# A change to a kernel

A Trainium2 kernel in Tile for eight cores. Each change is traced through the code before it is run; then its result is given, and at the end why.

## The inputs

From the reference program:

~~~python
D_MODEL = 1024
BATCH = 1
SEQ = 512
DEPTH = 1
MEM_LEN = 256
MOBA_HEADS = 8
MOBA_HEAD_DIM = 64
MOBA_BLOCK = 256
MOBA_TOPK = 3
FOX_HEADS = 8
FOX_HEAD_DIM = 64
MEM_HEADS = 4
MEM_HEAD_DIM = 128
Q_BLOCK = 128
ROPE_THETA = 500000.0
ROPE_FRACTION_DIV = 4
N_BRANCHES = 3
D_FF = ((-((-8 * D_MODEL) // 3)) + 255) // 256 * 256
NORM_EPS = 1e-6
MOBA_WIDTH = MOBA_HEADS * MOBA_HEAD_DIM
FOX_WIDTH = FOX_HEADS * FOX_HEAD_DIM
MEM_WIDTH = MEM_HEADS * MEM_HEAD_DIM
IN_SIZES = (MOBA_WIDTH,) * 3 + (FOX_WIDTH,) * 3 + (FOX_HEADS, MEM_WIDTH) + (D_MODEL,) * N_BRANCHES
D_IN = sum(IN_SIZES)
kernel_name = "hybrid_moba_fox_memory_layer"
_drawn_inputs = setup_float32
def setup_float32(seed: int = 0) -> dict:
    key = jax.random.key(0)
    ks = jax.random.split(key, 24)
    L = DEPTH
    def normal(k, shape, scale):
        return jax.random.normal(k, shape, jnp.float32) * scale
    def gain(k, shape):
        return 1.0 + 0.1 * jax.random.normal(k, shape, jnp.float32)
    return {
        "x": normal(ks[0], (BATCH, SEQ, D_MODEL), 1.0),
        "mem": normal(ks[1], (BATCH, MEM_LEN, D_MODEL), 1.0),
        "g_mix": gain(ks[2], (L, D_MODEL)),
        "w_in": normal(ks[3], (L, D_MODEL, D_IN), D_MODEL ** -0.5),
        "b_forget": 4.0 + 0.5 * jax.random.normal(ks[4], (L, FOX_HEADS), jnp.float32),
        "g_q_moba": gain(ks[5], (L, MOBA_HEAD_DIM)),
        "g_k_moba": gain(ks[6], (L, MOBA_HEAD_DIM)),
        "g_q_fox": gain(ks[7], (L, FOX_HEAD_DIM)),
        "g_k_fox": gain(ks[8], (L, FOX_HEAD_DIM)),
        "g_q_mem": gain(ks[9], (L, MEM_HEAD_DIM)),
        "g_k_mem": gain(ks[10], (L, MEM_HEAD_DIM)),
        "g_mem": gain(ks[11], (L, D_MODEL)),
        "w_mem_kv": normal(ks[12], (L, D_MODEL, 2 * MEM_WIDTH), D_MODEL ** -0.5),
        "w_br_moba": normal(ks[13], (L, MOBA_WIDTH, D_MODEL), MOBA_WIDTH ** -0.5),
        "w_br_fox": normal(ks[14], (L, FOX_WIDTH, D_MODEL), FOX_WIDTH ** -0.5),
        "w_br_mem": normal(ks[15], (L, MEM_WIDTH, D_MODEL), MEM_WIDTH ** -0.5),
        "w_out": normal(ks[16], (L, D_MODEL, D_MODEL), D_MODEL ** -0.5),
        "g_ffn": gain(ks[17], (L, D_MODEL)),
        "w_gate": normal(ks[18], (L, D_MODEL, D_FF), D_MODEL ** -0.5),
        "w_up": normal(ks[19], (L, D_MODEL, D_FF), D_MODEL ** -0.5),
        "w_down": normal(ks[20], (L, D_FF, D_MODEL), D_FF ** -0.5),
    }
def setup_float32(seed=0):
    import zlib
    import numpy as np
    out = dict(_drawn_inputs(seed))
    spreads = {}
    factors = {'g_q_moba': 5.983,
     'g_k_moba': 5.891,
     'g_q_fox': 4.584,
     'g_k_fox': 4.977,
     'g_q_mem': 8.0,
     'g_k_mem': 8.0,
     'g_mem': 6.234}
    for name, (base, spread) in spreads.items():
        noise = np.random.default_rng([zlib.crc32(name.encode()), seed]).standard_normal(out[name].shape)
        drawn = base * np.exp(spread * noise) if base else spread * noise
        out[name] = jnp.asarray(drawn.astype(out[name].dtype))
    for name, factor in factors.items():
        out[name] = (out[name] * factor).astype(out[name].dtype)
    return out
def setup_inputs():
    return {k: jnp.asarray(v).astype(jnp.bfloat16) for k, v in setup_float32(0).items()}
~~~

## The kernel

This version passes the check below. Parts that the changes do not touch are left out, as marked.

~~~python
from contextlib import ExitStack
import ml_dtypes
import numpy as np
from concourse import mybir, bass
bf = mybir.dt.bfloat16
f32 = mybir.dt.float32
AF = mybir.ActivationFunctionType
OP = mybir.AluOpType
AX = mybir.AxisListType
G = [list(range(8))]
ALL = ("core_a", "core_b", "hbm")
EPS = 1e-6
def input_shard_spec():
    return {
        "w_br_moba": (None, None, ALL),
        "w_br_fox": (None, None, ALL),
        "w_br_mem": (None, None, ALL),
        "w_out": (None, None, ALL),
        "w_gate": (None, None, ALL),
        "w_up": (None, None, ALL),
        "w_down": (None, ALL, None),
    }
def kernel(tc, ins, outs):
    _body(tc, ins, outs)
def _body(tc, ins, outs):
    nc = tc.nc
    V, S, P, T = nc.vector, nc.scalar, nc.gpsimd, nc.tensor
    x, mem, w = ins["x"], ins["mem"], ins["w_in"]
    out = outs[0]
    S.preload_act_table_set("natural_log_exp_and_others")
    def after(a, *bs):
        for b in bs:
            tc.add_manual_dep(a.ins, b.ins.name, mybir.DependencyInfo(mybir.DependencyClass.NoSync, mybir.DependencyReason.DATA),
                              reason="engine order")
    ii = np.arange(128)
    cb = np.zeros((128, 5, 128), np.float32)
    cb[:, 0] = np.eye(128)
    cb[:, 1] = (ii[:, None] <= ii[None, :]) * -1.0
    cb[:, 2] = -1.0
    cb[:, 3] = (ii[None, :] > ii[:, None]) * -1e30
    cb[:, 4] = 2 * np.eye(128)
    inv = 1.0 / (500000.0 ** (np.arange(8) * 2.0 / 16))
    ang = (np.arange(512)[:, None] * inv[None, :])
    cf = np.zeros((128, 2, 4, 16), np.float32)
    for t in range(4):
        a = ang[t * 128:(t + 1) * 128]
        cf[:, 0, t] = np.concatenate([np.cos(a), np.cos(a)], 1)
        cf[:, 1, t] = np.concatenate([np.sin(a), -np.sin(a)], 1)
    cbd = nc.inline_tensor(cb.reshape(128, 640).astype(ml_dtypes.bfloat16))
    cfd = nc.inline_tensor(cf.reshape(128, 128))
    es = ExitStack()
    sb = es.enter_context(tc.sbuf_pool(name="sb", bufs=1))
    wk = es.enter_context(tc.sbuf_pool(name="wk", bufs=2))
    w1 = es.enter_context(tc.sbuf_pool(name="w1", bufs=1))
    banks = [es.enter_context(tc.psum_pool(name=f"bank{i}", bufs=1)) for i in range(8)]
    def bank(i, shape, dt=f32):
        return banks[i].tile(shape, dt, name=f"b{i}", tag="b")
    yall = [sb.tile([128, 8, 256], bf, name=f"yall{c}") for c in range(2)]
    ycall = sb.tile([128, 8, 256], bf, name="ycall")
    mall = [sb.tile([128, 8, 128], bf, name=f"ma{c}") for c in range(4)]
    x2all = [sb.tile([128, 8, 128], bf, name=f"xa{c}") for c in range(4)]
    drs = [sb.tile([128, 8, 128], bf, name=f"dr{rt}") for rt in range(4)]
    fas = [sb.tile([128, 8, 128], bf, name=f"fa{rt}") for rt in range(4)]
    kvall = sb.tile([128, 8, 384], bf, name="kvall")
    every = [kvall, *yall, *yall, drs[3], fas[3], ycall, *mall, *x2all, *drs, *fas]
    cc = es.enter_context(tc.collective(replica_groups=G, shared_outs=[e[:] for e in every], sems=len(every)))
    left = list(cc.sems)
    def bcast(dst, src, pat, kind="repeat"):
        r = left.pop(0)
        inc = cc.remote_dma_broadcast_einops(dst, src, remote_sem=r, **{kind: pat})
        cc.wait_inc(r, inc, acquire=[dst])
    idt = sb.tile([128, 128], bf, name="idt")
    S.dma_start(out=idt[:], in_=cbd[:, 0:128])
    cbt = sb.tile([128, 4, 128], bf, name="cbt")
    idb, tri, triones, msk, id2 = idt[:], cbt[:, 0, :], cbt[:, 0:2, :], cbt[:, 2, :], cbt[:, 3, :]
    m1 = cbt[:, 1, :]
    xs = [sb.tile([128, 1024], bf, name=f"xs{t}") for t in range(4)]
    ms = sb.tile([128, 1024], bf, name="ms")
    wq = [sb.tile([128, 8, 194 - 2 * b], bf, name=f"wq{b}") for b in range(2)]
    V.memset(wq[0][:, :, 193:194], 0.0)
    wmk = sb.tile([128, 8, 128], bf, name="wmk")
    wmv = sb.tile([128, 8, 128], bf, name="wmv")
    wc = sb.tile([128, 8, 128], bf, name="wc")
    def cols(src, o, n):
        return src[0, :, bass.ds(o, n)].rearrange("(k p) c -> p k c", p=128)
    def load_x(t):
        nc.sync.dma_start(out=xs[t][:], in_=x[0, 128 * t:128 * t + 128, :])
    load_x(0)
    load_x(1)
    load_x(2)
    pid = nc.sync.partition_id()
    pidv = nc.vector.partition_id()
    h2 = pid // 2
    for b in range(2):
        if b == 1:
            nc.sync.dma_start(out=wq[0][:, :, 192:193], in_=cols(w, pid + 3072, 1))
        for j in range(3):
            nc.sync.dma_start(out=wq[1 - b][:, :, j * 64:j * 64 + 64],
                              in_=cols(w, pid * 64 + (b * 3 + j) * 512, 64))
    bfo = sb.tile([128, 1], bf, name="bfo")
    nc.sync.dma_start(out=bfo[:], in_=ins["b_forget"][0:1, bass.ds(pid, 1)].to_broadcast([128, 1]))
    cft = sb.tile([128, 2, 4, 16], f32, name="cft")
    nc.sync.dma_start(out=cft[:].rearrange("p a b c -> p (a b c)"), in_=cfd[:, :])
    grope = sb.tile([128, 2, 16], bf, name="grope")
    nc.sync.dma_start(out=grope[:, 0, :], in_=ins["g_q_moba"][0:1, 0:16].to_broadcast([128, 16]))
    nc.sync.dma_start(out=grope[:, 1, :], in_=ins["g_k_moba"][0:1, 0:16].to_broadcast([128, 16]))
    nc.sync.dma_start(out=wmk[:], in_=cols(ins["w_mem_kv"], h2 * 128, 128))
    load_x(3)
    nc.sync.dma_start(out=ms[:], in_=mem[0, bass.ds((pid % 2) * 128, 128), :])
    nc.sync.dma_start(out=wc[:], in_=cols(w, h2 * 128 + 3080, 128))
    nc.sync.dma_start(out=cbt[:].rearrange("p a b -> p (a b)"), in_=cbd[:, 128:640])
    gmemb = sb.tile([128, 2, 128], bf, name="gmemb")
    nc.sync.dma_start(out=gmemb[:, 0, :], in_=ins["g_q_mem"][0:1, :].to_broadcast([128, 128]))
    nc.sync.dma_start(out=gmemb[:, 1, :], in_=ins["g_k_mem"][0:1, :].to_broadcast([128, 128]))
    nc.sync.dma_start(out=wmv[:], in_=cols(ins["w_mem_kv"], h2 * 128 + 512, 128))
    grA = sb.tile([16, 128], bf, name="grA")
    S.dma_start(out=grA[0:8, :], in_=ins["g_mix"][0].rearrange("(k p) -> k p", p=128))
    S.dma_start(out=grA[8:16, :], in_=ins["g_mem"][0].rearrange("(k p) -> k p", p=128))
    grB = sb.tile([10, 128], bf, name="grB")
    P.dma_start(out=grB[0:1, 64:128], in_=ins["g_q_moba"][0:1, :])
    P.dma_start(out=grB[0:1, 0:64], in_=ins["g_q_fox"][0:1, :])
    P.dma_start(out=grB[1:2, 64:128], in_=ins["g_k_moba"][0:1, :])
    P.dma_start(out=grB[1:2, 0:64], in_=ins["g_k_fox"][0:1, :])
    P.dma_start(out=grB[2:10, :], in_=ins["g_ffn"][0].rearrange("(k p) -> k p", p=128))
    wg = sb.tile([128, 8, 384], bf, name="wg")
    for b in range(3):
        nc.sync.dma_start(out=wg[:, :, b * 128:b * 128 + 128],
                          in_=w[0, :, bass.ds(pid * 128 + 3592 + 1024 * b, 128)].rearrange("(k p) c -> p k c", p=128))
    wbr = sb.tile([128, 8, 128], bf, name="wbr")
    wbc = sb.tile([128, 4, 128], bf, name="wbc")
    xoT = sb.tile([128, 4, 128], bf, name="xoT")
    wo = sb.tile([128, 8, 128], bf, name="wo")
    wgu = sb.tile([128, 2, 8, 352], bf, name="wgu")
    wdn = sb.tile([128, 3, 1024], bf, name="wdn")
    def load_late():
        nc.sync.dma_start(out=wgu[:, 0], in_=ins["w_gate"][0].rearrange("(k p) c -> p k c", p=128))
        nc.sync.dma_start(out=wbr[64:128], in_=ins["w_br_moba"][0].rearrange("(r d) c -> d r c", d=64))
        nc.sync.dma_start(out=wbr[0:64], in_=ins["w_br_fox"][0].rearrange("(r d) c -> d r c", d=64))
        nc.sync.dma_start(out=wbc[:], in_=ins["w_br_mem"][0].rearrange("(r d) c -> d r c", d=128))
        nc.sync.dma_start(out=wo[:], in_=ins["w_out"][0].rearrange("(r d) c -> d r c", d=128))
    def load_up():
        nc.sync.dma_start(out=wgu[:, 1], in_=ins["w_up"][0].rearrange("(k p) c -> p k c", p=128))
    def load_wdn():
        nc.sync.dma_start(out=wdn[:, 0:2, :], in_=ins["w_down"][0, 0:256, :].rearrange("(k p) c -> p k c", p=128))
        nc.sync.dma_start(out=wdn[0:96, 2, :], in_=ins["w_down"][0, 256:352, :])
    with tc.manual_schedule():
        wz = sb.tile([128, 512], bf, name="wz")
        V.memset(wz[:], 0.0)
        ones = sb.tile([128, 1], bf, name="ones")
        V.memset(ones[:], 1.0)
        sel = sb.tile([33, 128], bf, name="sel")
        V.memset(sel[:], 0.0)
        V.memset(sel[0:1, :], 1.0)
        V.memset(sel[32:33, :], 1.0)
        cka = sb.tile([33, 512], bf, name="cka")
        V.memset(cka[:], 0.0)
        halfp = sb.tile([128, 1], f32, name="halfp")
        V.memset(halfp[:], -0.5)
        epst = sb.tile([128, 1], f32, name="epst")
        V.memset(epst[:], EPS)
        one1 = sb.tile([128, 1], f32, name="one1")
        V.memset(one1[:], 1.0)
        def warm(n):
            d = bank(7, [128, 512])
            for _ in range(n):
                T.matmul(d[:], lhsT=wz[:, 0:128], rhs=wz[:], start=True, stop=True)
        own = sb.tile([128, 1], bf, name="own")
        V.tensor_copy(own[:], wz[:, bass.ds(pidv % 2, 1)])
        warm(6)
        gT = sb.tile([128, 26], f32, name="gT")
        gqk = sb.tile([128, 128], f32, name="gqk")
        ropeC = sb.tile([128, 4, 2, 16], f32, name="ropeC")
        ropeS = sb.tile([128, 4, 2, 16], f32, name="ropeS")
        gqc = sb.tile([128, 1], f32, name="gqc")
        gkc = sb.tile([128, 1], f32, name="gkc")
        stat = sb.tile([128, 8, 3], f32, name="stat")
        xT = sb.tile([128, 4, 8, 128], bf, name="xT")
        mT = sb.tile([128, 1, 8, 128], bf, name="mT")
        def stats(i, src):
            sq = w1.tile([128, 1024], bf, name="sqj")
            S.activation(sq[:], src, AF.Square, accum_out=stat[:, i, 0:1])
        def rstat_eps(i, n):
            V.tensor_scalar(stat[:, i:i + n, 2], stat[:, i:i + n, 0], EPS / 1024, EPS * EPS, OP.mult, OP.add)
        def rstat(i, n, eps=True):
            if eps:
                rstat_eps(i, n)
            S.activation(stat[:, i:i + n, 1], stat[:, i:i + n, 0], AF.Ln, bias=epst[:], scale=1.0 / 1024)
            S.activation(stat[:, i:i + n, 1], stat[:, i:i + n, 1], AF.Exp, scale=-0.5)
        tps = {}
        fillers = []
        def gap():
            if fillers:
                fillers.pop(0)()
        def transp(key, src, b):
            tps[key] = tp = bank(b, [128, 8, 128], bf)
            for k in range(8):
                T.transpose(tp[:, k, :], src[:, k * 128:k * 128 + 128], idb)
        qT = [sb.tile([128, 2, 128], bf, name=f"qT{t}") for t in range(2)]
        kT = sb.tile([128, 4, 128], bf, name="kT")
        vv = [sb.tile([128, 2, 64], bf, name=f"vv{t}") for t in range(4)]
        lfh = sb.tile([128, 4], bf, name="lfh")
        lfl = sb.tile([128, 4], bf, name="lfl")
        ymf = [sb.tile([128, 256], bf, name=f"ymf{c}") for c in range(2)]
        def heads(pj):
            return pj[:, 0:512].rearrange("p (b c) -> p b c", b=2)
        class Pair:
            def __init__(self, p):
                self.p = p
                self.pj = [None, None]
            def proj(self, i, b):
                if self.pj[i] is None:
                    self.pj[i] = bank(2 * self.p + i, [128, 512])
                n = 193 - b
                for k in range(8):
                    T.matmul(self.pj[i][:, 256 * b:256 * b + n], lhsT=xT[:, 2 * self.p + i, k, :], rhs=wq[b][:, k, 0:n],
                             start=(k == 0), stop=(k == 7))
            def norm_sq(self, i):
                if i == 0:
                    self.sq = w1.tile([128, 2, 4, 64], f32, name="sqq")
                S.activation(self.sq[:, i].rearrange("p (b s) d -> p b (s d)", b=2), heads(self.pj[i])[:, :, 0:128], AF.Square)
            def norm_ss(self):
                p, pj = self.p, self.pj
                ps = slice(2 * p, 2 * p + 2)
                ss = wk.tile([128, 2, 4], f32, name="ss")
                V.tensor_reduce(ss[:].rearrange("p t a -> p (t a)"), self.sq[:].rearrange("p t a d -> p (t a) d"), axis=AX.X, op=OP.add)
                gap()
                V.scalar_tensor_tensor(ss[:], ss[:], 1.0 / 64, stat[:, ps, 2].unsqueeze(2).to_broadcast([128, 2, 4]), OP.mult, OP.add)
                self.sc = wk.tile([128, 2, 4], f32, name="sc")
                S.activation(self.sc[:], ss[:], AF.Ln)
                S.activation(self.sc[:], self.sc[:], AF.Exp, scale=-0.5)
            def forget(self, mid=None):
                p, pj = self.p, self.pj
                ps = slice(2 * p, 2 * p + 2)
                self.z = wk.tile([128, 2], f32, name="z")
                self.fa = wk.tile([128, 2], f32, name="fa")
                for i in range(2):
                    V.scalar_tensor_tensor(self.z[:, i:i + 1], pj[i][:, 192:193], stat[:, 2 * p + i, 1:2], bfo[:], OP.mult, OP.add)
                if mid is not None:
                    mid()
                gap()
                V.scalar_tensor_tensor(self.fa[:], self.z[:], -1.0, self.z[:], OP.mult, OP.min)
                S.activation(self.fa[:], self.fa[:], AF.Exp)
                S.activation(self.fa[:], self.fa[:], AF.Ln, bias=one1[:])
            def scale(self):
                p, pj, sc = self.p, self.pj, self.sc
                self.qk = qk = wk.tile([128, 2, 2, 2, 64], bf, name="qk")
# ... lines 247 to 250 left out
                ra = w1.tile([128, 2, 2, 2, 16], f32, name="ra")
# ... lines 252 to 258 left out
            def lf(self):
                p, fa, z = self.p, self.fa, self.z
                V.scalar_tensor_tensor(fa[:], z[:], 0.0, fa[:], OP.min, OP.subtract)
                gap()
                V.tensor_copy(lfh[:, 2 * p:2 * p + 2], fa[:])
                gap()
                V.tensor_tensor(lfl[:, 2 * p:2 * p + 2], fa[:], lfh[:, 2 * p:2 * p + 2], OP.subtract)
            def vals(self):
                for i in range(2):
                    S.activation(vv[2 * self.p + i][:], heads(self.pj[i])[:, :, 128:192], AF.Copy, scale=stat[:, 2 * self.p + i, 1:2])
            def turn(self, bk, bq):
                p, qk = self.p, self.qk
                tk, tq = bank(bk, [128, 2, 128], bf), bank(bq, [128, 2, 128], bf)
                for s, d in ((1, tk), (0, tq)):
                    for i in range(2):
                        T.transpose(d[:, i, :], qk[:, i, s].rearrange("p b d -> p (b d)"), idb)
                V.tensor_scalar(kT[:, 2 * p:2 * p + 2, :], tk[:], gkc[:], None, OP.mult)
                S.activation(qT[p][:], tq[:], AF.Copy, scale=gqc[:])
            def cums(self, b):
                p = self.p
                self.ck = ck = bank(b, [33, 2, 128])
                for i, (rhs, dst) in enumerate(((triones, ck[:]), (tri, ck[:, 1, :]))):
                    for l in (lfh, lfl):
                        T.matmul(dst, lhsT=l[:, 2 * p + i:2 * p + i + 1].to_broadcast([128, 33]), rhs=rhs,
                                 start=(i == 0 and l is lfh), stop=(i == 1 and l is lfl))
            def cums_hi(self):
                p, ck = self.p, self.ck
                c0 = slice(256 * p, 256 * p + 256)
                self.ckf = ckf = ck[:].rearrange("p a b -> p (a b)")
                self.tb = tb = wk.tile([33, 256], bf, name="tb")
                if p == 0:
                    S.copy(tb[32:33], ckf[32:33])
                    S.copy(cka[0:1, c0], ckf[0:1])
                else:
                    S.activation(tb[32:33], ckf[32:33], AF.Identity, bias=cbase[32:33])
                    S.activation(cka[0:1, c0], ckf[0:1], AF.Identity, bias=cbase[0:1])
            def cums_lo(self):
                c0 = slice(256 * self.p, 256 * self.p + 256)
                if self.p == 0:
                    V.tensor_tensor(cka[32:33, c0], self.ckf[32:33], self.tb[32:33], OP.subtract)
                    V.tensor_copy(cbase[:], self.ckf[:, 255:256])
                else:
                    V.scalar_tensor_tensor(cka[32:33, c0], self.ckf[32:33], cbase[32:33], self.tb[32:33], OP.add, OP.subtract)
        cbase = sb.tile([33, 1], f32, name="cbase")
        class Attn:
            def __init__(self, t, *bs, pr=None):
                self.t, self.n, self.bs = t, 128 * (t + 1), bs
                self.nm = w1.tile([128, 2], f32, name=f"nm{t}")
                self.rs = w1.tile([128, 2], f32, name=f"rs{t}")
                self.pr = sb.tile([128, 2, 128 * (t + 1)], bf, name=f"pr{t}") if pr is None else pr
                self.s = [None, None]
            def scores(self, part=False):
                t, n = self.t, self.n
                self.s = [bank(b, [128, n])[:] for b in self.bs]
                for h in (1, 0):
                    T.matmul(self.s[h], lhsT=qT[t // 2][h * 64:h * 64 + 64, t % 2, :],
                             rhs=kT[h * 64:h * 64 + 64, 0:t + 1, :].rearrange("p a b -> p (a b)"), start=True, stop=False)
                for h in (1, 0):
                    T.matmul(self.s[h][:, n - 128:n], lhsT=idb, rhs=msk, start=False, stop=(h == 1))
                if not part:
                    self.scores_b()
            def scores_b(self):
                T.matmul(self.s[0], lhsT=sel[:], rhs=cka[:, 0:self.n], start=False, stop=True)
            def top(self, hs=(1, 0)):
                for h in hs:
                    V.tensor_reduce(self.nm[:, h:h + 1], self.s[h], axis=AX.X, op=OP.max, negate=True)
            def exp(self, hs=(1, 0)):
                for h in hs:
                    S.activation(self.pr[:, h, :], self.s[h], AF.Exp, bias=self.nm[:, h:h + 1], accum_out=self.rs[:, h:h + 1])
            def inv(self):
                self.ri = sb.tile([128, 2], f32, name=f"ri{self.t}")
                V.reciprocal(self.ri[:], self.rs[:])
            def diag(self, E):
                self.dg = sb.tile([128, 2, 128], bf, name=f"dg{self.t}")
                for h in (1, 0):
                    if E is S:
                        S.activation(self.dg[:, h, :], idb, AF.Copy, scale=self.ri[:, h:h + 1])
                    else:
                        V.tensor_scalar(self.dg[:, h, :], idb, self.ri[:, h:h + 1], None, OP.mult)
            def turn(self, *bs):
                t = self.t
                self.pt = [None, None]
                if len(bs) == 1:
                    self.one = bank(bs[0], [128, 2, t + 1, 128])
                    self.pt = [self.one[:, 0], self.one[:, 1]]
                else:
                    self.one = None
                    self.pt = [bank(b, [128, t + 1, 128])[:] for b in bs]
                for h in (1, 0):
                    for j in range(t + 1):
                        T.matmul(self.pt[h][:, j, :], lhsT=self.pr[:, h, j * 128:j * 128 + 128], rhs=self.dg[:, h, :], start=True, stop=True)
            def evac(self, act=True):
                p = sb.tile([128, 2, self.t + 1, 128], bf, name=f"ptb{self.t}")
                self.pts = [p[:, 0], p[:, 1]]
                if self.one is not None:
                    (S.copy if act else V.tensor_copy)(p[:], self.one[:])
                else:
                    q = sb.tile([128, self.t + 1, 128], bf, name=f"pta{self.t}")
                    self.pts[1] = q[:]
                    (S.copy if act else V.tensor_copy)(q[:], self.pt[1])
                    S.copy(p[:, 0], self.pt[0])
            def pv(self, b):
                t = self.t
                self.y = y = bank(b, [128, 128])
                for h in (1, 0):
                    for j in range(t + 1):
                        T.matmul(y[h * 64:h * 64 + 64, :], lhsT=vv[j][:, h, :], rhs=self.pts[h][:, j], start=(j == 0), stop=(j == t))
            def done(self):
                t = self.t
                ts = slice((t % 2) * 128, (t % 2) * 128 + 128)
                V.tensor_copy(ymf[t // 2][:, ts], self.y[:])
                bcast(yall[t // 2][:, :, ts], ymf[t // 2][:, ts], "R p f -> S p R f")
        wkl = sb.tile([128, 8, 128], bf, name="wkl")
        wcl = sb.tile([128, 8, 128], bf, name="wcl")
        wkh = sb.tile([128, 8, 128], bf, name="wkh")
        wch = sb.tile([128, 8, 128], bf, name="wch")
        xhT = sb.tile([128, 2, 8, 128], bf, name="xhT")
        ftmp = [sb.tile([128, 8, 128], f32, name=f"ftmp{i}") for i in range(2)]
        def fold1(src, go, tmp):
            P.tensor_tensor(tmp[:], src[:], gT[:, go:go + 8].unsqueeze(2).to_broadcast([128, 8, 128]), OP.mult)
        def fold2(tmp, hi, lo):
            for ks in (slice(0, 4), slice(4, 8)):
                P.tensor_tensor(lo[:, ks], tmp[:, ks], hi[:, ks], OP.subtract)
        hv = pidv % 2
        kv = sb.tile([128, 384], bf, name="kv")
        kown = sb.tile([128, 2, 384], bf, name="kown")
        yc = sb.tile([128, 256], bf, name="yc")
        class Mem:
            def __init__(self):
                self.pj = {}
                self.kl = sb.tile([128, 2, 128], bf, name="kl")
                self.hi, self.lo = [sb.tile([128, 2, 128], bf, name=f"hl{n}") for n in "ab"]
            def proj(self, g, b, i, lo, ks=range(8)):
                if (g, i) not in self.pj:
                    if g == 0:
                        self.kvb = bank(b, [128, 2, 128])
                    self.pj[g, i] = bank(b, [128, 128])[:] if g else self.kvb[:, 0]
                src, hl = ((mT, (wkh, wkl)), (xhT, (wch, wcl)))[g]
                for k in ks:
                    T.matmul(self.pj[g, i], lhsT=src[:, i, k, :], rhs=hl[lo][:, k, :], start=(k == 0 and not lo), stop=(k == 7 and lo == 1))
            def projv(self, b):
                self.pvv = self.kvb[:, 1]
                for k in range(8):
                    T.matmul(self.pvv, lhsT=mT[:, 0, k, :], rhs=wmv[:, k, :], start=(k == 0), stop=(k == 7))
            def vals(self):
                S.activation(kv[:, 256:384], self.pvv, AF.Copy, scale=self.ksc[:, 1:2])
            def knorm_sq(self):
                self.ksq = w1.tile([128, 128], f32, name="ksq")
                self.kss = w1.tile([128, 2], f32, name="kss")
                S.activation(self.ksq[:], self.pj[0, 0], AF.Square, accum_out=self.kss[:, 0:1])
            def knorm_eps(self):
                rstat_eps(4, 1)
                V.tensor_scalar(self.kss[:, 1:2], stat[:, 4, 0:1], 1.0 / 1024, EPS, OP.mult, OP.add)
            def knorm(self):
                V.scalar_tensor_tensor(self.kss[:, 0:1], self.kss[:, 0:1], 1.0 / 128, stat[:, 4, 2:3], OP.mult, OP.add)
                self.ksc = w1.tile([128, 2], f32, name="ksc")
                S.activation(self.ksc[:], self.kss[:], AF.Ln)
                S.activation(self.ksc[:], self.ksc[:], AF.Exp, scale=-0.5)
            def kfin(self):
                kf = self.ksq
                V.scalar_tensor_tensor(self.kl[:, 0], self.pj[0, 0], self.ksc[:, 0:1], gqk[:], OP.mult, OP.mult)
                V.scalar_tensor_tensor(kf[:], self.pj[0, 0], self.ksc[:, 0:1], gqk[:], OP.mult, OP.mult)
                gap()
                V.tensor_tensor(self.kl[:, 1], kf[:], self.kl[:, 0], OP.subtract)
            def kturn(self, b):
                self.ktt = bank(b, [128, 2, 128], bf)
                for j in range(2):
                    T.transpose(self.ktt[:, j], self.kl[:, j], idb)
            def kevac(self):
                V.tensor_copy(kv[:, 0:256].rearrange("p (a b) -> p a b", a=2), self.ktt[:])
                bcast(kvall[:], kv[:], "R p f -> S p R f")
            def kget(self):
                V.tensor_copy(kown[:], kvall[:, bass.ds((pidv // 2) * 2, 2), :])
            def norm_sq(self):
                self.ss = w1.tile([128, 2], f32, name="ssm")
                for i in range(2):
                    sq = w1.tile([128, 128], f32, name="sqm")
                    S.activation(sq[:], self.pj[1, i], AF.Square, accum_out=self.ss[:, i:i + 1])
            def norm_ss(self):
                ss = self.ss
                V.scalar_tensor_tensor(ss[:], ss[:], 1.0 / 128, stat[:, 5:7, 2], OP.mult, OP.add)
                self.sc = w1.tile([128, 2], f32, name="scm")
                S.activation(self.sc[:], ss[:], AF.Ln)
                S.activation(self.sc[:], self.sc[:], AF.Exp, scale=-0.5)
            def high(self):
                for i in range(2):
                    S.copy(self.hi[:, i], self.pj[1, i])
            def low(self):
                for i in range(2):
                    V.tensor_tensor(self.lo[:, i], self.pj[1, i], self.hi[:, i], OP.subtract)
            def turn(self, b):
                self.tt = bank(b, [128, 2, 2, 128], bf)
                for j, s_ in enumerate((self.hi, self.lo)):
                    for i in range(2):
                        T.transpose(self.tt[:, j, i, :], s_[:, i, :], idb)
            def evac(self):
                t2 = sb.tile([128, 2, 2, 128], bf, name="hlt")
                V.tensor_copy(t2[:], self.tt[:])
                self.qh, self.ql = t2[:, 0], t2[:, 1]
            def scores(self, b, t):
                if t == 0:
                    self.s = [None, None]
                    self.mx, self.nm, self.rs = [w1.tile([128, 2], f32, name=f"{n}m") for n in ("mx", "nm", "rs")]
                    self.pr = w1.tile([128, 2, 256], bf, name="prm")
                self.s[t] = s = bank(b, [128, 256])
                for n, (q, k) in enumerate(((self.qh, 0), (self.qh, 1), (self.ql, 0))):
                    T.matmul(s[:], lhsT=q[:, t, :], rhs=kown[:, :, k * 128:k * 128 + 128], start=(n == 0), stop=(n == 2))
            def top(self, t):
                V.tensor_reduce(self.mx[:, t:t + 1], self.s[t][:], axis=AX.X, op=OP.max)
            def neg(self, t):
                V.scalar_tensor_tensor(self.nm[:, t:t + 1], self.mx[:, t:t + 1], -1.0, self.sc[:, t:t + 1], OP.mult, OP.mult)
            def exp(self, t):
                S.activation(self.pr[:, t], self.s[t][:], AF.Exp, bias=self.nm[:, t:t + 1], scale=self.sc[:, t:t + 1],
                             accum_out=self.rs[:, t:t + 1])
            def diag(self):
                ri = wk.tile([128, 2], f32, name="ri")
                V.reciprocal(ri[:], self.rs[:])
                gap()
                self.dg = w1.tile([128, 2, 128], bf, name="dgm")
                for t in range(2):
                    V.tensor_scalar(self.dg[:, t, :], idb, ri[:, t:t + 1], None, OP.mult)
            def pturn(self, b):
                self.pt = pt = bank(b, [128, 2, 256])
                for t in range(2):
                    for j in range(2):
                        T.matmul(pt[:, j, t * 128:t * 128 + 128], lhsT=self.pr[:, t, j * 128:j * 128 + 128], rhs=self.dg[:, t, :],
                                 start=True, stop=True)
            def pevac(self):
                self.pts = w1.tile([128, 2, 256], bf, name="ptsm")
                V.tensor_copy(self.pts[:], self.pt[:])
            def out(self, b):
                self.y = y = bank(b, [128, 256])
                for j in range(2):
                    T.matmul(y[:], lhsT=kown[:, j, 256:384], rhs=self.pts[:, j, :], start=(j == 0), stop=(j == 1))
        rb = sb.tile([128, 4], bf, name="rb")
        rbc = sb.tile([128, 512], f32, name="rbc")
        th = [sb.tile([128, 3, 256], bf, name=f"th{c}") for c in range(2)]
        gas = {}
        def rows_r(b):
            rbp = bank(b, [128, 512])
            for t in range(4):
                T.matmul(rbp[:, t * 128:t * 128 + 128], lhsT=rb[:, t:t + 1].to_broadcast([128, 128]), rhs=idb, start=True, stop=True)
            return lambda: S.copy(rbc[:], rbp[:])
        def fold_wg(b):
            P.tensor_tensor(wg[:, :, b * 128:b * 128 + 128], wg[:, :, b * 128:b * 128 + 128],
                            gT[:, 0:8].unsqueeze(2).to_broadcast([128, 8, 128]), OP.mult)
        def fold_wgu(i):
            for k in (0, 4):
                P.tensor_tensor(wgu[:, i, k:k + 4, :], wgu[:, i, k:k + 4, :],
                                gT[:, 18 + k:22 + k].unsqueeze(2).to_broadcast([128, 4, 352]), OP.mult)
        pefill = []
        complete = set()
        def pgap(n=1):
            for _ in range(n):
                if pefill:
                    pefill.pop(0)()
        def gate(b, c, bk):
            def mm(k):
                if k == 0:
                    gas[b, c] = bk[:, b % 2 if b < 2 else c]
                if k == 7:
                    complete.add((b, c))
                T.matmul(gas[b, c], lhsT=wg[:, k, b * 128:b * 128 + 128], rhs=xT[:, 2 * c:2 * c + 2, k, :], start=(k == 0), stop=(k == 7))
            pefill.extend([lambda k=k: mm(k) for k in range(8)])
        def gate_mul(b, c):
            while (b, c) not in complete:
                pgap()
            gs = w1.tile([128, 256], bf, name=f"gs{b}{c}")
            V.tensor_tensor(gs[:], gas[b, c], rbc[:, 256 * c:256 * c + 256], OP.mult)
            gas[b, c] = gs
        def gate_act(b, c):
            S.activation(th[c][:, b, :], gas[b, c][:], AF.Tanh, scale=0.5)
        mms, zs, zcs = {}, {}, {}
        def branch(c, b0, b1):
            z = [bank(b0, [128, 256]), bank(b1, [128, 256])]
            for r in range(8):
                for h in range(2):
                    T.matmul(z[h][:], lhsT=wbr[h * 64:h * 64 + 64, r, :], rhs=yall[c][h * 64:h * 64 + 64, r, :],
                             start=(r == 0), stop=(r == 7))
            zs[c] = z
        def branch_mul(c):
            z = zs[c]
            mm = [wk.tile([128, 256], bf, name=f"mm{b}") for b in range(3)]
            V.scalar_tensor_tensor(mm[0][:], th[c][:, 0, :], 1.0, z[1][:], OP.add, OP.mult)
            V.scalar_tensor_tensor(mm[1][:], th[c][:, 1, :], 1.0, z[0][:], OP.add, OP.mult)
            V.tensor_tensor(mm[2][:], mm[0][:], mm[1][:], OP.add)
            mms[c] = mm[2]
        FF = ((0, 128), (128, 128), (256, 96))
        rsl = [slice(rt * 128, rt * 128 + 128) for rt in range(4)]
        st = [dict() for _ in range(4)]
        r2 = [sb.tile([128, 1], f32, name=f"r2{rt}") for rt in range(4)]
        x2o = [sb.tile([128, 128], bf, name=f"x2o{c}") for c in range(4)]
        def merge(c, b):
            zc = bank(b, [128, 2, 128])
            for t in range(2):
                for r in range(4):
                    T.matmul(zc[:, t, :], lhsT=wbc[:, r, :], rhs=ycall[:, 2 * r + c, t * 128:t * 128 + 128], start=(r == 0), stop=(r == 3))
                zcs[2 * c + t] = zc[:, t, :]
        def merge_mul(rt):
            c, t = rt // 2, rt % 2
            m2 = wk.tile([128, 128], bf, name="m2")
            V.scalar_tensor_tensor(m2[:], th[c][:, 2, t * 128:t * 128 + 128], 1.0, zcs[rt], OP.add, OP.mult)
            mg = sb.tile([128, 128], bf, name=f"mg{rt}")
            V.tensor_tensor(mg[:], m2[:], mms[c][:, t * 128:t * 128 + 128], OP.add)
            bcast(mall[rt][:], mg[:], "R p f -> S p R f")
        def proj_out(rt, b):
            xp = bank(b, [128, 128])
            for r in range(8):
                T.matmul(xp[:], lhsT=wo[:, r, :], rhs=mall[rt][:, r, :], start=(r == 0), stop=(r == 7))
            V.scalar_tensor_tensor(x2o[rt][:], xp[:], 0.5, xoT[:, rt, :], OP.mult, OP.add)
            bcast(x2all[rt][:], x2o[rt][:], "R p f -> S p R f")
        def sq2(rt):
            st[rt]["sq"] = sq = wk.tile([128, 8, 128], bf, name="sq2")
            V.tensor_tensor(sq[:], x2all[rt][:], x2all[rt][:], OP.mult)
        def sums(rt, b):
            sq = st[rt]["sq"]
            ssp = bank(b, [128, 1])
            for k in range(8):
                T.matmul(ssp[:], lhsT=sq[:, k, :], rhs=ones[:], start=(k == 0), stop=(k == 7))
            rr = r2[rt][:]
            V.tensor_scalar(rr, ssp[:], 1.0 / 1024, EPS, OP.mult, OP.add)
            P.tensor_tensor(rr, rr, halfp[:], OP.pow)
        def up(rt, i, b, mid=None):
            st[rt][i] = gu = bank(b, [128, 352])
            for k in range(8):
                if k == 6 and mid is not None:
                    mid()
                T.matmul(gu[:], lhsT=x2all[rt][:, k, :], rhs=wgu[:, i, k, :], start=(k == 0), stop=(k == 7))
        def silu(rt):
            st[rt]["sg"] = sg = wk.tile([128, 352], bf, name="sg")
            S.activation(sg[:], st[rt][0][:], AF.Silu, scale=r2[rt][:])
        def mul(rt):
            st[rt]["act"] = act = wk.tile([128, 352], bf, name="act")
            V.scalar_tensor_tensor(act[:], st[rt][1][:], r2[rt][:], st[rt]["sg"][:], OP.mult, OP.mult)
        def turn(rt, b):
            act = st[rt]["act"]
            ta = bank(b, [128, 3, 128], bf)
            for i, (o, n) in enumerate(FF):
                T.transpose(ta[0:n, i, :], act[:, o:o + n], idb)
            st[rt]["aT"] = aT = wk.tile([128, 3, 128], bf, name="aT")
            S.copy(aT[:, 0:2, :], ta[:, 0:2, :])
            S.copy(aT[0:96, 2, :], ta[0:96, 2, :])
        def down(rt, *bs, mid=None):
            aT = st[rt]["aT"]
            db = wk.tile([128, 8, 128], bf, name="db")
# ... lines 604 to 618 left out
        def down_halves(rt, *bs):
            aT = st[rt]["aT"]
            for j, b in enumerate(bs):
                cs = slice(j * 64, j * 64 + 64)
                dn = bank(b, [128, 8, 64])
                for i, (o, n) in enumerate(FF):
                    T.matmul(dn[:], lhsT=aT[0:n, i, :], rhs=wdn[0:n, i, :].rearrange("p (a b) -> p a b", a=8)[:, :, cs],
                             start=(i == 0), stop=(i == 2))
                db = wk.tile([128, 8, 64], bf, name=f"dbh{j}")
                S.copy(db[:], dn[:])
                bcast(drs[rt][:, :, cs], db[:], "R p S f -> S p R f", "rearrange")
        def fin_halves(rt, b):
            for j in range(2):
                cs = slice(j * 64, j * 64 + 64)
                fo = bank(b + j, [128, 64])
                T.matmul(fo[:], lhsT=x2o[rt][:], rhs=idb[:, cs], start=True, stop=False)
                for r in range(8):
                    T.matmul(fo[:], lhsT=idb, rhs=drs[rt][:, r, cs], start=False, stop=(r == 7))
                fs = wk.tile([128, 64], bf, name=f"fsh{j}")
                V.tensor_copy(fs[:], fo[:])
                bcast(fas[rt][:, :, cs], fs[:], "R p f -> S p R f")
            nc.sync.dma_start(out=out[0, rt * 128:rt * 128 + 128, :], in_=fas[rt][:].rearrange("p a b -> p (a b)"))
        def fin_own(rt, b):
            fo = bank(b, [128, 128])
            T.matmul(fo[:], lhsT=x2o[rt][:], rhs=idb, start=True, stop=True)
            S.copy(ftmp[rt][:, 7], fo[:])
        def fin_v(rt):
# ... lines 646 to 651 left out
            fs = wk.tile([128, 128], bf, name=f"fs{rt}")
            V.tensor_tensor(fs[:], t1, t2[:, 1], OP.add)
            bcast(fas[rt][:], fs[:], "R p f -> S p R f")
            nc.sync.dma_start(out=out[0, rt * 128:rt * 128 + 128, :], in_=fas[rt][:].rearrange("p a b -> p (a b)"))
        def fin(rt, b):
            fo = bank(b, [128, 128])
            T.matmul(fo[:], lhsT=x2o[rt][:], rhs=idb, start=True, stop=False)
            for r in range(8):
                T.matmul(fo[:], lhsT=idb, rhs=drs[rt][:, r, :], start=False, stop=(r == 7))
            fs = wk.tile([128, 128], bf, name="fs")
            V.tensor_copy(fs[:], fo[:])
            bcast(fas[rt][:], fs[:], "R p f -> S p R f")
            nc.sync.dma_start(out=out[0, rt * 128:rt * 128 + 128, :], in_=fas[rt][:].rearrange("p a b -> p (a b)"))
        transp("x0", xs[0], 4)
        stats(0, xs[0][:])
        gps = bank(6, [128, 16], bf)
        T.transpose(gps[:], grA[:], idb[0:16, 0:16])
        transp("x1", xs[1], 5)
        transp("x2", xs[2], 3)
# ... lines 671 to 678 left out
        gX = [sb.tile([128, 8, 128], bf, name=f"gX{i}") for i in range(2)]
        for i in range(2):
            P.tensor_copy(gX[i][:], gT[:, 8 * i:8 * i + 8].unsqueeze(2).to_broadcast([128, 8, 128]))
        pa, pb = Pair(0), Pair(1)
        def fold_wq(b, c0, c1, ks=slice(0, 8)):
            n = ks.stop - ks.start
            V.tensor_tensor(wq[b][:, ks, c0:c1], wq[b][:, ks, c0:c1],
                            gT[:, ks].unsqueeze(2).to_broadcast([128, n, c1 - c0]), OP.mult)
# ... lines 687 to 689 left out
        fold_wq(1, 128, 192, slice(4, 8))
        pa.proj(0, 1)
        pa.proj(1, 1)
        pb.proj(0, 1)
        fold_wq(0, 192, 193)
        for j in range(3):
            V.tensor_tensor(wq[0][:, :, j * 64:j * 64 + 64], wq[0][:, :, j * 64:j * 64 + 64], gX[0][:, :, 0:64], OP.mult)
        pa.proj(0, 0)
        pa.norm_sq(0)
        pa.proj(1, 0)
        gps2 = bank(7, [128, 10], bf)
        T.transpose(gps2[:], grB[:], idb[0:10, 0:10])
        pa.norm_sq(1)
        for i in range(2):
            for tab, k in ((ropeC, 0), (ropeS, 1)):
                V.tensor_tensor(tab[:, :, i, :], cft[:, k, :, :], grope[:, i, :].unsqueeze(1).to_broadcast([128, 4, 16]), OP.mult)
        fold1(wmk, 8, ftmp[0])
        V.tensor_tensor(wkh[:], wmk[:], gX[1][:], OP.mult)
        pb.proj(0, 0)
        stats(3, xs[3][:])
        pa.norm_ss()
        V.tensor_copy(gT[:, 16:26], gps2[:])
        V.tensor_scalar(gqc[:], gT[:, 16:17], 0.125, None, OP.mult)
        V.tensor_copy(gkc[:], gT[:, 17:18])
        V.memset(gqc[64:80, :], 0.125)
        V.memset(gkc[64:80, :], 1.0)
        transp("x3", xs[3], 5)
        V.tensor_copy(xT[:, 3], tps["x3"][:])
        transp("m", ms, 6)
        fillers += [lambda: V.tensor_copy(mT[:, 0], tps["m"][:])]
        fillers += [lambda: V.tensor_tensor(wch[:], wc[:], gX[0][:], OP.mult)]
        pa.scale()
        fold2(ftmp[0], wkh, wkl)
        stats(4, ms[:])
        pa.vals()
        rstat(2, 2)
        pb.norm_sq(0)
        pb.proj(1, 1)
        pb.proj(1, 0)
        pb.norm_sq(1)
        V.tensor_copy(rb[:], stat[:, 0:4, 1])
        for k in range(4):
            S.activation(wmv[:, k], wmv[:, k], AF.Copy, scale=gT[:, 8 + k:9 + k])
        for i in range(2):
            V.tensor_copy(xhT[:, i:i + 1], xT[:, bass.ds(hv * 2 + i, 1)])
        fillers += [lambda: V.tensor_scalar(gqk[:], gmemb[:, 0, :], 128 ** -0.5, None, OP.mult)]
        fillers += [lambda: V.tensor_tensor(gqk[:], gqk[:], gmemb[:, 1, :], OP.mult)]
        pa.forget()
        pb.norm_ss()
        m = Mem()
        m.proj(0, 5, 0, 0)
        m.proj(0, 5, 0, 1)
        m.knorm_sq()
        m.knorm_eps()
        pa.turn(4, 6)
        S_rbc = rows_r(7)
        S_rbc()
        V.tensor_tensor(wmv[:, 4:8], wmv[:, 4:8], gX[1][:, 4:8], OP.mult)
        fillers += [m.knorm]
        pb.scale()
        pa.lf()
        m.proj(1, 1, 0, 0)
        m.proj(1, 0, 1, 0)
        m.projv(5)
        m.vals()
        fold1(wc, 0, ftmp[1])
        fold2(ftmp[1], wch, wcl)
        for b in range(3):
            fold_wg(b)
        for ks in (range(0, 4), range(4, 8)):
            m.proj(1, 1, 0, 1, ks)
            m.proj(1, 0, 1, 1, ks)
        m.norm_sq()
        pb.turn(6, 7)
        pa.cums(4)
        m.kfin()
        g01 = bank(7, [128, 2, 256])
        gate(0, 0, g01)
        gate(1, 0, g01)
        g2 = bank(0, [128, 2, 256])
        gate(2, 0, g2)
        gate(2, 1, g2)
        V.tensor_copy(stat[:, 5:7, 2], stat[:, bass.ds(hv * 2, 2), 2])
        pa.cums_hi()
        pgap(4)
        m.kturn(5)
        m.norm_ss()
        m.kevac()
        m.high()
        pb.forget(pb.vals)
        pa.cums_lo()
        V.memset(wgu[0:1, 0, 0, 0:1], 0.0)
        load_late()
        fold_wgu(0)
        a0, a1, a2, a3 = Attn(0, 4, 5), Attn(1, 3, 6), Attn(2, 4, 5), Attn(3, 6, 2, pr=gX[1][:].rearrange("p (h a) b -> p h (a b)", h=2))
        pgap(4)
        a0.scores()
        m.low()
        pb.lf()
        pgap(3)
        m.turn(6)
        pb.cums(2)
        pgap(3)
        a0.top()
        m.evac()
        pgap(6)
        a0.exp()
        a1.scores(True)
        pb.cums_hi()
        a0.inv()
        m.kget()
        pb.cums_lo()
        a0.diag(S)
        m.scores(1, 0)
        a1.scores_b()
        m.scores(2, 1)
        a1.top((1,))
        m.top(0)
        a1.top((0,))
        m.neg(0)
        m.top(1)
        a1.exp((1,))
        a0.turn(5)
        a0.evac()
        m.exp(0)
        m.neg(1)
        a1.exp((0,))
        m.exp(1)
        a2.scores()
        a1.inv()
        a1.diag(V)
        a0.pv(3)
        m.diag()
        a1.turn(6)
        a1.evac()
        a0.done()
        m.pturn(1)
        a2.top((1,))
        pgap(3)
        m.pevac()
        a1.pv(3)
        a2.exp((1,))
        m.out(1)
        a1.done()
        V.tensor_copy(yc[:], m.y[:])
        bcast(ycall[:], yc[:], "R p f -> S p R f")
        V.memset(wgu[0:1, 1, 0, 0:1], 0.0)
        load_up()
        fold_wgu(1)
        a2.top((0,))
        gate_mul(0, 0)
        a3.scores()
        pgap(1)
        a2.exp((0,))
        a3.top((1,))
        pre = S.preload_act_table_set("exp_and_others")
        gate_mul(1, 0)
        gate_mul(2, 0)
        a2.inv()
        a2.diag(V)
        for b in range(3):
            gate_act(b, 0)
        a3.exp((1,))
        branch(0, 3, 4)
        branch_mul(0)
        a3.top((0,))
        a3.exp((0,))
        a2.turn(5, 1)
        a2.evac()
        merge(0, 7)
        merge_mul(0)
        merge_mul(1)
        g11 = bank(1, [128, 2, 256])
        gate(0, 1, g11)
        gate(1, 1, g11)
        pgap(11)
        a2.pv(3)
        a3.inv()
        a3.diag(V)
        a2.done()
        V.tensor_copy(xoT[:], xT[:, :, bass.ds(pidv, 1), :].rearrange("p t o c -> p t (o c)"))
        a3.turn(2, 6)
        a3.evac()
        pgap(5)
        proj_out(0, 5)
        proj_out(1, 4)
        gate_mul(0, 1)
        gate_mul(1, 1)
        gate_act(0, 1)
        gate_act(1, 1)
        a3.pv(3)
        a3.done()
        V.memset(wdn[0:1, 0, 0:1], 0.0)
        load_wdn()
        gate_mul(2, 1)
        gate_act(2, 1)
        pre = S.preload_act_table_set("silu_and_others")
        up(0, 0, 3)
        sq2(0)
        sq2(1)
        branch(1, 2, 6)
        branch_mul(1)
        merge(1, 5)
        merge_mul(2)
        merge_mul(3)
        up(0, 1, 0)
        fin_own(0, 2)
        fin_own(1, 6)
        sums(0, 7)
        sums(1, 1)
        up(1, 0, 5)
        silu(0)
        mul(0)
        proj_out(2, 2)
        proj_out(3, 6)
        turn(0, 1)
        up(1, 1, 4)
        silu(1)
        sq2(2)
        mul(1)
        down(0, 2, 6)
        sq2(3)
        turn(1, 1)
        up(2, 0, 3)
        sums(2, 7)
        down(1, 5, 4)
        fin_v(0)
# ... lines 917 to 919 left out
        sums(3, 7)
        up(3, 0, 2, mid=lambda: turn(2, 1))
        silu(3)
        up(3, 1, 6)
        fin_v(1)
        mul(3)
        down(2, 3, 0, mid=lambda: turn(3, 5))
        down_halves(3, 4, 1)
        fin(2, 2)
# ... lines 929 to 931 left out
~~~

## The check

Each version is built for the chip and then run in the instruction-level simulator with its race detector on. The run must end, and the outputs must be finite and agree with the reference within bounds. A version can fail by a data race, a semaphore race, a deadlock, NaN or inf, wrong values, a read of memory that it has not written, or a refusal by the build. The simulator fills memory that was never written with NaN and refuses most reads of bytes that still belong to an earlier tile. Tile gives a tile its slot at its first write; tiles of one tag take their slots in the order in which the code first writes them, while other ready work may be reordered; a deadlock over slots is found when the kernel is built.

## Change 1, to the kernel above

~~~diff
--- before.py
+++ after.py
@@ -33,12 +33,11 @@
             tc.add_manual_dep(a.ins, b.ins.name, mybir.DependencyInfo(mybir.DependencyClass.NoSync, mybir.DependencyReason.DATA),
                               reason="engine order")
     ii = np.arange(128)
-    cb = np.zeros((128, 5, 128), np.float32)
+    cb = np.zeros((128, 4, 128), np.float32)
     cb[:, 0] = np.eye(128)
     cb[:, 1] = (ii[:, None] <= ii[None, :]) * -1.0
     cb[:, 2] = -1.0
     cb[:, 3] = (ii[None, :] > ii[:, None]) * -1e30
-    cb[:, 4] = 2 * np.eye(128)
     inv = 1.0 / (500000.0 ** (np.arange(8) * 2.0 / 16))
     ang = (np.arange(512)[:, None] * inv[None, :])
     cf = np.zeros((128, 2, 4, 16), np.float32)
@@ -46,7 +45,7 @@
         a = ang[t * 128:(t + 1) * 128]
         cf[:, 0, t] = np.concatenate([np.cos(a), np.cos(a)], 1)
         cf[:, 1, t] = np.concatenate([np.sin(a), -np.sin(a)], 1)
-    cbd = nc.inline_tensor(cb.reshape(128, 640).astype(ml_dtypes.bfloat16))
+    cbd = nc.inline_tensor(cb.reshape(128, 512).astype(ml_dtypes.bfloat16))
     cfd = nc.inline_tensor(cf.reshape(128, 128))
     es = ExitStack()
     sb = es.enter_context(tc.sbuf_pool(name="sb", bufs=1))
@@ -71,9 +70,8 @@
         cc.wait_inc(r, inc, acquire=[dst])
     idt = sb.tile([128, 128], bf, name="idt")
     S.dma_start(out=idt[:], in_=cbd[:, 0:128])
-    cbt = sb.tile([128, 4, 128], bf, name="cbt")
-    idb, tri, triones, msk, id2 = idt[:], cbt[:, 0, :], cbt[:, 0:2, :], cbt[:, 2, :], cbt[:, 3, :]
-    m1 = cbt[:, 1, :]
+    cbt = sb.tile([128, 3, 128], bf, name="cbt")
+    idb, tri, triones, msk = idt[:], cbt[:, 0, :], cbt[:, 0:2, :], cbt[:, 2, :]
     xs = [sb.tile([128, 1024], bf, name=f"xs{t}") for t in range(4)]
     ms = sb.tile([128, 1024], bf, name="ms")
     wq = [sb.tile([128, 8, 194 - 2 * b], bf, name=f"wq{b}") for b in range(2)]
@@ -108,7 +106,7 @@
     load_x(3)
     nc.sync.dma_start(out=ms[:], in_=mem[0, bass.ds((pid % 2) * 128, 128), :])
     nc.sync.dma_start(out=wc[:], in_=cols(w, h2 * 128 + 3080, 128))
-    nc.sync.dma_start(out=cbt[:].rearrange("p a b -> p (a b)"), in_=cbd[:, 128:640])
+    nc.sync.dma_start(out=cbt[:].rearrange("p a b -> p (a b)"), in_=cbd[:, 128:512])
     gmemb = sb.tile([128, 2, 128], bf, name="gmemb")
     nc.sync.dma_start(out=gmemb[:, 0, :], in_=ins["g_q_mem"][0:1, :].to_broadcast([128, 128]))
     nc.sync.dma_start(out=gmemb[:, 1, :], in_=ins["g_k_mem"][0:1, :].to_broadcast([128, 128]))
@@ -128,15 +126,15 @@
                           in_=w[0, :, bass.ds(pid * 128 + 3592 + 1024 * b, 128)].rearrange("(k p) c -> p k c", p=128))
     wbr = sb.tile([128, 8, 128], bf, name="wbr")
     wbc = sb.tile([128, 4, 128], bf, name="wbc")
+    nc.sync.dma_start(out=wbr[64:128], in_=ins["w_br_moba"][0].rearrange("(r d) c -> d r c", d=64))
+    nc.sync.dma_start(out=wbr[0:64], in_=ins["w_br_fox"][0].rearrange("(r d) c -> d r c", d=64))
+    nc.sync.dma_start(out=wbc[:], in_=ins["w_br_mem"][0].rearrange("(r d) c -> d r c", d=128))
     xoT = sb.tile([128, 4, 128], bf, name="xoT")
     wo = sb.tile([128, 8, 128], bf, name="wo")
     wgu = sb.tile([128, 2, 8, 352], bf, name="wgu")
     wdn = sb.tile([128, 3, 1024], bf, name="wdn")
     def load_late():
         nc.sync.dma_start(out=wgu[:, 0], in_=ins["w_gate"][0].rearrange("(k p) c -> p k c", p=128))
-        nc.sync.dma_start(out=wbr[64:128], in_=ins["w_br_moba"][0].rearrange("(r d) c -> d r c", d=64))
-        nc.sync.dma_start(out=wbr[0:64], in_=ins["w_br_fox"][0].rearrange("(r d) c -> d r c", d=64))
-        nc.sync.dma_start(out=wbc[:], in_=ins["w_br_mem"][0].rearrange("(r d) c -> d r c", d=128))
         nc.sync.dma_start(out=wo[:], in_=ins["w_out"][0].rearrange("(r d) c -> d r c", d=128))
     def load_up():
         nc.sync.dma_start(out=wgu[:, 1], in_=ins["w_up"][0].rearrange("(k p) c -> p k c", p=128))
@@ -773,64 +771,60 @@
         pa.cums_hi()
         pgap(4)
         m.kturn(5)
+        m.high()
         m.norm_ss()
         m.kevac()
-        m.high()
+        pa.cums_lo()
+        m.low()
         pb.forget(pb.vals)
-        pa.cums_lo()
         V.memset(wgu[0:1, 0, 0, 0:1], 0.0)
         load_late()
         fold_wgu(0)
         a0, a1, a2, a3 = Attn(0, 4, 5), Attn(1, 3, 6), Attn(2, 4, 5), Attn(3, 6, 2, pr=gX[1][:].rearrange("p (h a) b -> p h (a b)", h=2))
         pgap(4)
         a0.scores()
-        m.low()
+        pgap(2)
+        m.turn(1)
+        a1.scores()
         pb.lf()
-        pgap(3)
-        m.turn(6)
         pb.cums(2)
-        pgap(3)
         a0.top()
         m.evac()
+        a1.top()
         pgap(6)
         a0.exp()
-        a1.scores(True)
+        a1.exp()
         pb.cums_hi()
         a0.inv()
+        a0.diag(V)
         m.kget()
-        pb.cums_lo()
-        a0.diag(S)
-        m.scores(1, 0)
-        a1.scores_b()
-        m.scores(2, 1)
-        a1.top((1,))
-        m.top(0)
-        a1.top((0,))
-        m.neg(0)
-        m.top(1)
-        a1.exp((1,))
         a0.turn(5)
         a0.evac()
+        m.scores(1, 0)
+        m.scores(2, 1)
+        a1.inv()
+        m.top(0)
+        m.top(1)
+        m.neg(0)
+        m.neg(1)
+        a1.diag(V)
+        pgap(2)
         m.exp(0)
-        m.neg(1)
-        a1.exp((0,))
         m.exp(1)
+        pb.cums_lo()
+        a0.pv(3)
+        a1.turn(6)
+        a0.done()
+        a1.evac()
         a2.scores()
-        a1.inv()
-        a1.diag(V)
-        a0.pv(3)
         m.diag()
-        a1.turn(6)
-        a1.evac()
-        a0.done()
         m.pturn(1)
+        a1.pv(3)
+        m.pevac()
         a2.top((1,))
-        pgap(3)
-        m.pevac()
-        a1.pv(3)
-        a2.exp((1,))
         m.out(1)
         a1.done()
+        a2.exp((1,))
         V.tensor_copy(yc[:], m.y[:])
         bcast(ycall[:], yc[:], "R p f -> S p R f")
         V.memset(wgu[0:1, 1, 0, 0:1], 0.0)
~~~

### Trace

1. The hunks, in order.
 - Hunks 1 to 3: `cb` goes from 5 planes to 4, `cbd` from 640 columns to 512; `2 * np.eye(128)` goes.
 - Hunk 4: `cbt` becomes [128, 3, 128]; the names `id2` and `m1` go.
 - Hunk 5: the `cbt` load reads `cbd[:, 128:512]`.
 - Hunk 6: the loads of `wbr` (two halves) and `wbc` leave `load_late` and are issued on the sync queue after the `wg` loads.
 - Hunk 7: a reordering from `m.kturn(5)` to `a2.exp((1,))`. `m.high`, `m.low` and `pa.cums_lo` move; `m.turn` goes from bank 6 to bank 1; `a1.scores(True)` plus `scores_b` becomes one `a1.scores()`; `a0.diag(S)` becomes `a0.diag(V)`; `pb.cums_lo` moves down; the `pgap` counts change. Banks touched: 0 to 6; also `cka`, `cbase`, `pefill`.

2. Constants. 4*128 = 512 matches the reshape, and 512-128 = 384 = 3*128 matches the new `cbt`. Planes 0, 1, 2 of `cbt` are `cb` 1, 2, 3: `tri`, `-1.0`, `msk`. `triones` is `cbt[:, 0:2, :]`, still inside. No printed line uses `id2` or `m1`; the left-out lines cannot be judged and no verdict rests on them.

3. Early loads. Who else touches `wbr` and `wbc`? The printed readers are `branch` (`lhsT=wbr[...]`) and `merge` (`lhsT=wbc[...]`), both much later, and each tile is written only by these DMAs. The two `wbr` halves fill partitions 64:128 and 0:64, so all 128 are covered. The gating memsets before `load_late` and `load_up` name only `wgu`. Closed by the read in `branch(0, 3, 4)`, which Tile orders after the DMA.

4. Bank 1. It first holds `m.pj[1, 0]` (from `m.proj(1, 1, 0, 0)`). Its readers are `m.norm_sq`, `m.high`, `m.low`. All three are now written before `m.turn(1)`, whose tile [128, 2, 2, 128] bf16 takes 1024 B. `m.evac` reads it, and only later does `m.scores(1, 0)` take the bank; `m.top(0)` and `m.exp(0)` read that before `m.pturn(1)`; `m.pevac` comes before `m.out(1)`. Every old reader precedes the next owner, so this chain holds.

5. Banks 3 and 6 for the earlier `a1.scores()`. `Attn(1, 3, 6)` puts head 0 in bank 3 and head 1 in bank 6. Bank 3 held `pb.pj[1]`; its last readers are in `pb.forget(pb.vals)`, written before. Bank 6 held `tk` of `pb.turn(6, 7)`, read by that method's `V.tensor_scalar`, also before. Does `scores_b` read unwritten `cka`? It reads `cka[:, 0:256]`: row 0 from `pa.cums_hi`, row 32 from `pa.cums_lo`, both earlier, the rest zero from `V.memset(cka[:], 0.0)`. Later, `a0.pv(3)` follows `a1.exp()`, `a1.pv(3)` follows `a0.done()`, and `a1.turn(6)` follows `a1.exp()`.

6. Bank 0 and the `pefill` count. The list holds 32 items: 1-8 gate(0,0), 9-16 gate(1,0), 17-24 gate(2,0), 25-32 gate(2,1). Item 17 first writes `g2` in bank 0, where `m.pj[1, 1]` sat until `m.low`. New counts: 4, then 8, 10, 16, and 18 after the `pgap(2)` before `m.exp(0)`. Item 17 falls after `m.low`. The later `pgap(1)` gives 19, and `gate_mul(2, 0)` loops `while (b, c) not in complete` up to item 24. At `g11` the remainder is 8, as 4+4+3+3+6+3+1 = 24 gave before. Gates sharing a bank are issued one whole group at a time, so no `first_mm` falls inside an open group there.

7. Bank 2. It holds `pb.pj[0]`, then `ck` from `pb.cums(2)`: `self.ck = ck = bank(b, [33, 2, 128])`. Readers of that tile are `pb.cums_hi` (S: `tb`, `cka[0:1]`) and `pb.cums_lo` (V: `V.scalar_tensor_tensor(cka[32:33, c0], self.ckf[32:33], cbase[32:33], self.tb[32:33], ...)`). The next owner is `m.scores(2, 1)`, through `self.s[t] = s = bank(b, [128, 256])`. The pool is `bufs=1` with the single tag "b", so there is one slot. Is `pb.cums_lo` still ahead of `m.scores(2, 1)`?
 Old order: `pb.cums_hi`, `a0.inv`, `m.kget`, `pb.cums_lo`, `a0.diag(S)`, `m.scores(1, 0)`, `a1.scores_b`, `m.scores(2, 1)`. It was.
 New order: `pb.cums_hi`, `a0.inv`, `a0.diag(V)`, `m.kget`, `a0.turn(5)`, `a0.evac`, `m.scores(1, 0)`, `m.scores(2, 1)`, `a1.inv`, `m.top(0)`, `m.top(1)`, `m.neg(0)`, `m.neg(1)`, `a1.diag(V)`, `pgap(2)`, `m.exp(0)`, `m.exp(1)`, `pb.cums_lo`. It is not: the last reader of `ck` is now written after the first write of the next tile in the same slot.

8. What that does to the engines. The first matmul of `m.scores(2, 1)` needs the slot, which is freed when every accessor of `ck` is done, `pb.cums_lo` on VectorE included. On VectorE, `m.top(1)` stands ahead of `pb.cums_lo` and reads `self.s[1]`, the product of those matmuls. The Trainium skill states that VectorE's queue is strict FIFO, and the code is under `tc.manual_schedule()`. So TensorE waits for `pb.cums_lo`, which waits behind `m.top(1)`, which waits for TensorE. Could another buffer break the ring? `banks[2]` has `bufs=1`, so no.

9. Could reordering by the scheduler rescue it? Moving `pb.cums_lo` above `m.top(1)` would be needed, and the manual schedule keeps the written order. Even if the slot were handed over early, `pb.cums_lo` would read bytes belonging to the score tile; but slots are released only after all accessors, so the cycle comes first and is found at build.

10. The remaining places. Bank 4: `pa.cums_lo` reads `pa.ck` before `a0.scores` takes the bank; `a2.scores` comes after `a0.exp`. Bank 5: `m.kevac` precedes `a0.scores`, and `a0.evac` precedes `a2.scores`. `cbase` is written in `pa.cums_lo` before `pb.cums_hi` reads it. `a2.scores` reads `cka[:, 0:384]` after `pb.cums_lo`. `a0.diag(V)` is a bf16 `tensor_scalar` with a [128, 1] fp32 scalar, the form `a1.diag(V)` uses. Broadcast order (`kvall`, two of `yall[0]`, `ycall`) is unchanged, so each `left.pop(0)` gives the same semaphore.

11. Weighing. The moves in banks 0, 1, 3, 4, 5 and 6 hold. Bank 2 holds a cycle that does not depend on timing: TensorE at `m.scores(2, 1)` against VectorE at `m.top(1)` and `pb.cums_lo`. No race or wrong value can be met ahead of it, since the build itself resolves slots. The forecast is a deadlock over the single slot of bank 2, reported at build.

Verdict before the run: it deadlocks (chance of passing: 3 in 100).

### Result

The version deadlocked.

~~~text
concourse.bass_interp.DeadlockException: Deadlock detected!
Tile b2_753 (needed by I-754, InstMatmult from kernel.py::463) is waiting for a slot of tag 'b' of pool 'bank2' (bufs=1); all of that tag's slots are held by b2_710.
If the tiles on a line above must be live at the same time, raise bufs= for their tag or give some of them another tag.
Core 0, ins I-755, InstMatmult from kernel.py::463 deadlocked waiting for instruction I-754, InstMatmult from kernel.py::463 to start in instruction I-755
Core 0, ins I-756, InstMatmult from kernel.py::463 deadlocked waiting for instruction I-755, InstMatmult from kernel.py::463 to start in instruction I-756
Core 0, ins I-760, InstTensorReduce from kernel.py::465 deadlocked waiting for instruction I-756, InstMatmult from kernel.py::463 to complete in instruction I-760
Core 0, ins I-761, InstTensorScalarPtr from kernel.py::467 deadlocked waiting for instruction I-760, InstTensorReduce from kernel.py::465 to start in instruction I-761
Core 0, ins I-762, InstTensorScalarPtr from kernel.py::467 deadlocked waiting for instruction I-760, InstTensorReduce from kernel.py::465 to complete in instruction I-762
Core 0, ins I-762, InstTensorScalarPtr from kernel.py::467 deadlocked waiting for instruction I-761, InstTensorScalarPtr from kernel.py::467 to start in instruction I-762
Core 0, ins I-764, InstTensorScalarPtr from kernel.py::335 deadlocked waiting for instruction I-762, InstTensorScalarPtr from kernel.py::467 to start in instruction I-764
Core 0, ins I-765, InstTensorScalarPtr from kernel.py::335 deadlocked waiting for instruction I-764, InstTensorScalarPtr from kernel.py::335 to start in instruction I-765
Core 0, ins I-766, InstMatmult from kernel.py::519 deadlocked waiting for instruction I-756, InstMatmult from kernel.py::463 to start in instruction I-766
Core 0, ins I-767, InstMatmult from kernel.py::519 deadlocked waiting 
~~~

## Trying a fix

Step 7 found it. `b2_753` is the score tile of `m.scores(2, 1)`, `b2_710` the `ck` of `pb.cums(2)`; I-760 is `m.top(1)`, ahead of `pb.cums_lo`. The repair must write `pb.cums_lo()` before that tile; its old place after `m.kget()` does so.

~~~diff
--- before.py
+++ after.py
@@ -799,4 +799,5 @@
         a0.diag(V)
         m.kget()
+        pb.cums_lo()
         a0.turn(5)
         a0.evac()
@@ -812,5 +813,4 @@
         m.exp(0)
         m.exp(1)
-        pb.cums_lo()
         a0.pv(3)
         a1.turn(6)
~~~

`pb.cums_lo` now follows `pb.cums_hi`, which gives `tb`, and precedes the next tile of bank 2, so the slot is freed without `m.top(1)`. Its write touches only `cka` columns 256 to 511, which `a1.scores` does not read and `a2.scores` reads later. The remaining risk is a second fault among the moved calls that the deadlock hid; the other banks' order was recounted and holds, so a pass is likely. Chance of passing: 91 in 100.

The patched version passed the check.

The run confirms that, with `pb.cums_lo()` back after `m.kget()`, the ring is gone and no second fault shows; the patched version was not run on a chip. The patch cures the fault and gives up only the later place of that call. "The repair must write `pb.cums_lo()` before that tile" is too strong: `ck` and the score tile in different banks would also part the ring.

## Why change 1 failed

A one-slot bank passes on only after the old tile's last reader, so nothing ahead of that reader on its own engine may need the bank's next tile. The rule comes from the code (`bufs=1`, `tc.manual_schedule()`) and the message's engine-order waits. Before the change `pb.cums_lo()` stood ahead of `m.scores(1, 0)`, and nothing ahead of it on VectorE needed bank 2's next tile.

On a chip. The build stops while the instructions are being ordered, so no program exists and nothing reaches a chip.

The trace in hindsight. Steps 7 and 8 decided it: the order around `pb.cums_lo` and the ring through `m.top(1)` agree with the message's chain, which is cut off before it reaches `pb.cums_lo`.

Step 1 numbers seven hunks where the diff prints six (the change of `cb` and `cbd` is hunks 1 and 2, the reordering hunk 6), and its "Banks touched: 0 to 6" leaves out bank 7: the first 16 `pgap` items write `g01` there. That bank holds, because `gate_mul(0, 0)` and `gate_mul(1, 0)` read `g01` before `merge(0, 7)` takes it.

Step 3 names the readers rightly, but its closing sentence covers `wbr` only: `branch(0, 3, 4)` does not read `wbc`, which is read by `merge(0, 7)`. The conclusion that both are read after the loads stands. Step 4 is false in "It first holds": bank 1 held `pa.pj[1]` before `m.pj[1, 0]`, and the change does not touch that handover.

The counts of step 6 hold: 4, 8, 10, 16, 18, 19, with 24 done by `gate_mul(2, 0)` and 8 left; the old sum 4+4+3+3+6+3+1 is 24. The result settles the doubt in step 9, whether ordering could rescue `pb.cums_lo`: it did not. The patched version keeps the change's moves in banks 0, 1, 3, 4, 5 and 6, so those closures are borne out in the simulator. No verdict rested on left-out lines.

To carry over. When a reader is moved later under a manual schedule, check that it still stands before the next tile's first write in its one-slot PSUM bank, or at least before any work on its own engine that needs that next tile.
